# A change to a kernel

A Trainium2 kernel in raw Bass. Each change is traced through the code before it is run; then its result is given, and at the end why.

## The inputs

From the reference program:

~~~python
D_MODEL = 1024
BATCH = 1
SEQ = 512
DEPTH = 1
N_META = 16
POOL_WIDTH = D_MODEL // 2
POOL_WINDOWS = (2, 4, 8, 16)
POOL_GROUP = POOL_WIDTH // len(POOL_WINDOWS)
N_HEADS = 8
HEAD_DIM = 64
ATTN_WIDTH = N_HEADS * HEAD_DIM
Q_BLOCK = 128
RMS_EPS = 1e-6
IN_SIZES = (POOL_WIDTH, POOL_WIDTH, ATTN_WIDTH, ATTN_WIDTH, ATTN_WIDTH, ATTN_WIDTH, N_HEADS, D_MODEL, D_MODEL)
N_IN = 2 * POOL_WIDTH + 4 * ATTN_WIDTH + N_HEADS + 2 * D_MODEL
CHUNK = 64
TOKEN_BLOCK = 128
EPS = 1e-6
SB_HEADS = 8
SB_HEAD_DIM = 64
SB_WIDTH = SB_HEADS * SB_HEAD_DIM
MLA_HEADS = 8
MLA_NOPE_DIM = 64
MLA_ROPE_DIM = 32
MLA_QK_DIM = MLA_NOPE_DIM + MLA_ROPE_DIM
MLA_V_DIM = 64
MLA_Q_RANK = 384
MLA_KV_RANK = 256
MLA_WIDTH = MLA_HEADS * MLA_V_DIM
ROPE_THETA = 10000.0
MIX_WIDTH = SB_WIDTH + MLA_WIDTH
IN_SPLITS = (SB_WIDTH, 2 * SB_WIDTH, 3 * SB_WIDTH,
             3 * SB_WIDTH + MLA_Q_RANK,
             3 * SB_WIDTH + MLA_Q_RANK + MLA_KV_RANK)
PEER_HEADS = 8
PEER_N_KEYS = 128
def setup_inputs(seed=0):
    out = dict(first_inputs(seed))
    for name, value in second_inputs(seed + 1).items():
        if name != "x":
            out[name + "_2"] = value
    return out
def setup_inputs(seed=0):
    import zlib
    import numpy as np
    out = dict(_drawn_inputs(seed))
    spreads = {}
    factors = {'norm_g': 5.179,
     'attn_norm_2': 2.85,
     'cq_norm_2': 5.763,
     'ckv_norm_2': 3.749,
     'q_norm_2': 5.486,
     'k_norm_2': 6.265,
     'sb_out_norm_2': 5.436,
     'mla_out_norm_2': 5.411,
     'ffn_norm_2': 8.0,
     'peer_w_q_2': 5.318,
     'peer_sub_keys_2': 5.292,
     'peer_u_2': 5.856,
     'peer_v_2': 5.298}
    for name, (base, spread) in spreads.items():
        noise = np.random.default_rng([zlib.crc32(name.encode()), seed]).standard_normal(out[name].shape)
        drawn = base * np.exp(spread * noise) if base else spread * noise
        out[name] = __import__('jax').numpy.asarray(drawn.astype(out[name].dtype))
    for name, factor in factors.items():
        out[name] = (out[name] * factor).astype(out[name].dtype)
    return out
~~~

## The kernel

This version passes the check below. Parts that the changes do not touch are left out, as marked.

~~~python
from contextlib import ExitStack
from itertools import chain
import numpy as np
import concourse.bass as bass
from concourse import mybir
ALU = mybir.AluOpType
ACT = mybir.ActivationFunctionType
F32 = mybir.dt.float32
# ... lines 9 to 14 stand in the diff
T = 512
NT = T // P
META = 16
L = META + T
KC = D // P
H = 8
HD = 64
# ... lines 22 to 24 left out
BELOW = -3e38
CQ, CKV, ROPE = 384, 256, 32
LAT = CQ + CKV + ROPE
QK = 96
NK = 128
TOPK = 16
# ... lines 31 to 33 left out
TP2 = float(np.float32(np.round((TWO_PI - TP1) * 2**21) / 2**21))
TP3 = float(np.float32(TWO_PI - TP1 - TP2))
MAGIC = 1.5 * 2**23
G = 2
TG = NT // G
W = TG * P
LG = META + W
SLOTS = 5
SW = 2048
UNITS = 129
# ... lines 44 to 49 stand in the diff
def build(nc, a, out):
    ctx = ExitStack()
    with ctx:
        def sb(name, shape, dt=F32):
            return ctx.enter_context(nc.sbuf_tensor("sb_" + name, shape, dt))
        def sem(name):
            return ctx.enter_context(nc.semaphore(name))
# ... lines 57 to 72 left out
        angle = sb("angle", [P, 2, NT * ROPE // 2])
        posi = sb("posi", [P, NT], I32)
        posf = sb("posf", [P, NT])
        iota = sb("iota", [P, NK])
        utail = sb("utail", [P, CH, META])
        poolw = sb("poolw", [P, CH, P])
        f_w = sb("f_w", [P, KC, H])
        idx = sb("idx", [P, NT, H * TOPK], U32)
# ... lines 81 to 87 stand in the diff
            n = int(np.prod(shape))
            assert at + n <= AW, (at, n, AW)
            v = arena[:, at:at + n]
            if len(shape) == 2:
                v = v.rearrange("p (a b) -> p a b", a=shape[0])
            elif len(shape) == 3:
                v = v.rearrange("p (a b c) -> p a b c", a=shape[0], b=shape[1])
            return v
        at = 0
# ... lines 97 to 107 left out
        kT = cut(first_at, CH, L)
        vtok = cut(first_at + CH * L, NT, T)
        vmeta = cut(first_at + CH * L + NT * T, T)
        assert CH * L + NT * T + T <= at - first_at
# ... lines 112 to 129 stand in the diff
        za = cut(tb + KC * LG + CH * W, CH, W)
        zp = cut(tb + KC * LG + 2 * CH * W, CH, W)
        gates_at = tb + KC * LG + 3 * CH * W
        gate = cut(gates_at, 2, KC, W)
# ... lines 134 to 142 left out
        assert CH * LG + 5 * LG <= 3 * D
# ... lines 144 to 162 left out
        pq = cut(scratch + 8 * T + KC * P, 2, 4, P)
        assert max(scratch + 8 * T + KC * P + 8 * P, rows_at + 4 * H * QK + 2 * H * ROPE) <= layer_end
        early = [cut(layer_end + n * D, D) for n in range(EARLY_BUFS)]
        diag = poolw
# ... lines 167 to 173 stand in the diff
        x2r = cut(tb, TG, D)
        ostage = cut(tb + TG * D, D)
        last_scores = (UNITS - 5) % SLOTS
        gathered = list(early)
# ... lines 178 to 185 left out
        OVER = range(len(gathered), len(gathered) + (HALF * TG * P) // D - TG - 1)
# ... lines 187 to 189 left out
        w_landed = [sem(f"w_landed{i}") for i in range(SLOTS)]
        x_in = sem("x_in"); gain_in = sem("gain_in"); small_in = sem("small_in"); xres_in = sem("xres_in")
        grow_in = sem("grow_in"); consts = sem("consts"); pool_chain = sem("pool_chain")
        dense_done = sem("dense_done"); act_evac = sem("act_evac"); dve_evac = sem("dve_evac")
        act_chain = sem("act_chain"); dve_chain = sem("dve_chain")
        ss_done = sem("ss_done"); norm_rms = sem("norm_rms"); xn_done = sem("xn_done")
        tanh_done = sem("tanh_done"); pooled = sem("pooled"); decay_x = sem("decay_x")
        decay_ln = sem("decay_ln"); decay_done = sem("decay_done")
        s_done = sem("s_done"); max_done = sem("max_done"); exp_done = sem("exp_done")
        norm_done = sem("norm_done"); pT_done = sem("pT_done"); pT_copied = sem("pT_copied")
        pv_done = sem("pv_done"); y_done = sem("y_done"); merged_done = sem("merged_done")
        x1_done = sem("x1_done"); x1_ss = sem("x1_ss"); x1_rms = sem("x1_rms"); xn2_done = sem("xn2_done")
        rope_arg = sem("rope_arg"); trig_done = sem("trig_done")
        lat_ss = sem("lat_ss"); lat_rms = sem("lat_rms"); lat_norm = sem("lat_norm")
        row_sq = sem("row_sq"); rows_squared = sem("rows_squared"); row_rms = sem("row_rms")
        rope_done = sem("rope_done")
        osq_done = sem("osq_done"); og_done = sem("og_done"); oss_done = sem("oss_done")
        oms_done = sem("oms_done"); out_rms = sem("out_rms")
        s2_done = [sem("sb_scores"), sem("ml_scores")]; exp2_done = [sem("sb_exp"), sem("ml_exp")]
        ml_max = sem("ml_max"); ml_norm = sem("ml_norm")
        pT2_done = [sem("sb_pT"), sem("ml_pT")]; pT2_copied = [sem("sb_pT_copied"), sem("ml_pT_copied")]
        pv2_done = sem("pv2_done")
        z_abs = sem("z_abs"); sp_done = sem("sp_done"); zr_done = sem("zr_done")
# ... lines 213 to 219 stand in the diff
        acc_read = sem("acc_read"); out_sent = sem("out_sent")
        rank_ready = sem("rank_ready"); rank_mm = sem("rank_mm"); rank_copied = sem("rank_copied")
        pick_ones = sem("pick_ones"); pick_done = sem("pick_done"); pick_scaled = sem("pick_scaled"); pick_used = sem("pick_used"); spread_done = sem("spread_done")
        d_used = sem("d_used")
        tile_landed = {b: sem(f"tile{b}") for b in RING}
        plan, index = [], {}
        def group(tag, bank, by):
            index[tag] = len(plan)
# ... lines 228 to 233 left out
        def evac_count(tag):
            n = index[tag]
            by = plan[n][1]
            return evac_sem[by], sum(b == by for _, b in plan[:n + 1])
        def wait_evac(eng, tag):
            s, n = evac_count(tag)
            eng.wait_ge(s, n)
        def wait_group(eng, tag):
            eng.wait_ge(dense_done, index[tag] + 1)
        def bank(tag):
            return psum[:, plan[index[tag]][0], :]
        def wait_bank(pe, tag):
            n = index[tag]
            before = [m for m in range(n) if plan[m][0] == plan[n][0]]
            if before:
                by = plan[before[-1]][1]
                pe.wait_ge(evac_sem[by], sum(b == by for _, b in plan[:before[-1] + 1]))
        GATES = [(s, c) for s in range(2) for c in range(KC // 2)]
        before_attention, dense_a, dense_v = {}, {}, {}
        for g in range(G):
# ... lines 254 to 308 left out
            dense_a[g] = sum(b == "A" for _, b in plan)
            dense_v[g] = sum(b == "V" for _, b in plan)
        PREP = [("xT", 0), ("xT", 1), ("q", 0), ("q", 1), ("s", 0), ("q", 2), ("s", 1), ("q", 3), ("s", 2), ("s", 3)]
        NP = len(PREP)
# ... lines 313 to 371 left out
        def scores_of(t):
            if t % TG == 0:
                return sc
            if t < TG:
                return x1.rearrange("p a b -> p (a b)").rearrange("p (a b) -> p a b", b=P)
            return wring[:, last_scores, :].rearrange("p (a b) -> p a b", b=P)
# ... lines 378 to 386 left out
        CHUNKS = NT * H
        def head(kind, k, rows=range(TOPK)):
# ... lines 389 to 399 left out
        def beside_second(b):
            v0 = sum(vector_rows(m) for m in range(b))
            t0 = sum(tensor_rows(m) for m in range(b))
            return BY_VECTOR[v0:v0 + vector_rows(b)] + BY_TENSOR[t0:t0 + tensor_rows(b)]
        WITH_TILES = range(19, 25)
        LATER = [("u", k) for k in range(27, CHUNKS)] + [("v", 19)]
        LAST = range(20, CHUNKS)
        order_of_dmas = [row for k in range(EARLY_CHUNKS) for row in head("u", k)]
        order_of_dmas += [("d", i, 0) for i in range(NK)] + head("u", 16)
# ... lines 409 to 415 left out
        assert GATHERS == len(place) == CHUNKS * TOPK + (CHUNKS - EARLY_CHUNKS) * TOPK + NK
        LATE = EARLY_CHUNKS * TOPK
        ROWS = LATE + NK
# ... lines 419 to 422 left out
        for k in range(EARLY_CHUNKS, CHUNKS):
# ... lines 424 to 442 left out
        for n in range(GATHERS):
            b = buf(n)
            had[n] = seen.get(b)
            way = b, order_of_dmas[n][0] == "d"
            uses[way] = uses.get(way, 0) + 1
            count_of[n] = 16 * uses[way]
            seen[b] = n
        def wait_buffer(eng, n):
            b = buf(n)
            if had[n] is not None:
                kind, k, j = order_of_dmas[had[n]]
                if kind == "u":
                    eng.wait_ge(u_used, TOPK * k + j + 1)
                elif kind == "d":
                    eng.wait_ge(d_used, k + 1)
                else:
                    eng.wait_ge(vector_used if on_vector(k, j) else v_used, v_at[k, j] + 1)
            elif b in KEYS:
                eng.wait_ge(s2_done[0], NA * G)
                eng.wait_ge(s2_done[1], NA * G)
                eng.wait_ge(pv2_done, NA * G)
            elif b in RING:
# ... lines 465 to 473 stand in the diff
            for n, (src, _) in enumerate(units):
                if n >= SLOTS:
                    sp.wait_ge(*units[n - SLOTS][1])
# ... lines 477 to 485 left out
            sp.wait_ge(d_used, NK)
# ... lines 487 to 493 left out
        def _(gp):
            count = [0]
            def link(ins):
                count[0] += 1
                ins.then_inc(pool_chain, 1)
                gp.wait_ge(pool_chain, count[0])
# ... lines 500 to 503 left out
            for j in range(ROPE // 2):
                nc.gpsimd.memset(freq[:, j:j + 1], float(INV_FREQ[j]))
# ... lines 506 to 515 left out
            nc.gpsimd.iota(iota[:], [[1, NK]], base=0, channel_multiplier=0,
                           allow_small_or_imprecise_dtypes=True)
            link(nc.gpsimd.memset(masks[0:64, 2, 64:P], NEG))
            gp.sem_inc(consts, 1)
            def column(at, n, src):
                gp.dma_start(gains[:, at:at + n], src.rearrange("(c p) -> p c", p=P),
                             allow_slow_non_contiguous=True).then_inc(small_in, 16)
            gp.dma_start(f_w[:], chunks(w_in[:, F:F + H]), allow_slow_non_contiguous=True).then_inc(small_in, 16)
            gp.dma_start(gains[0:H, 40:41], a["b_forget"].rearrange("a h -> h a"),
                         allow_slow_non_contiguous=True).then_inc(small_in, 16)
            gp.dma_start(poolw[:], a["pool_w"][0].rearrange("g c d -> c g d")).then_inc(small_in, 16)
            column(GP, 4, a["pool_scale"][0])
            gp.dma_start(gain_row[:], a["final_norm_g"].partition_broadcast(P)).then_inc(small_in, 16)
            column(GA2, 8, a["attn_norm_2"][0])
            column(GC, 3, a["cq_norm_2"][0])
            column(GKV, 2, a["ckv_norm_2"][0])
            column(GSB, 4, a["sb_out_norm_2"][0])
            column(GML, 4, a["mla_out_norm_2"][0])
            gp.dma_start(posi[:], a["positions_2"].rearrange("a (t p) -> p (a t)", p=P),
# ... lines 535 to 544 stand in the diff
                table = a["peer_u_2" if kind == "u" else "peer_v_2"][0]
                t, at_ = k // H, (k % H) * TOPK + j
                nc.gpsimd.indirect_dma_start(gathered[buf(n)], None, table,
                                             bass.IndirectOffsetOnAxis(ap=idx[:, t, at_:at_ + 1], axis=0))\
# ... lines 549 to 551 left out
        def _(act):
            done = [0]
            count = [0]
            def link(ins):
                count[0] += 1
                ins.then_inc(act_chain, 1)
                act.wait_ge(act_chain, count[0])
            def freed(ins, tag):
                done[0] += 1
                assert evac_count(tag) == (act_evac, done[0]), tag
# ... lines 562 to 661 left out
            def first_output(g):
                if g:
                    act.wait_ge(x2_sent, 16 * TG)
                    act.wait_ge(p_xn, TG)
                    act.wait_ge(top_done, TG * H)
# ... lines 667 to 751 left out
            def evac_prep(t, n):
                kind, j = PREP[n]
                act.wait_ge(prep_mm, NP * t + n + 1)
                src = prep_ps(t, n).rearrange("p (a b) -> p a b", b=P)
                if kind == "s":
# ... lines 757 to 759 left out
                    elif t == 2:
                        act.wait_ge(top_done, H)
# ... lines 762 to 766 left out
                nc.scalar.copy(dst, src).then_inc(prep_evac, 1)
# ... lines 768 to 851 left out
            def exp_soft(k):
                t, c = divmod(k, H)
                cols = slice(c * TOPK, (c + 1) * TOPK)
                act.wait_ge(soft_in, k + 1)
                nc.scalar.activation(soft[:, t, cols], soft[:, t, cols], ACT.Exp,
                                     accum_out=pstat[:, 0, k:k + 1]).then_inc(soft_exp, 1)
            def gelu(k0, k1):
                t = k0 // H
                act.wait_ge(u_used, k1 * TOPK)
                cols = slice((k0 % H) * TOPK, (k0 % H + k1 - k0) * TOPK)
                nc.scalar.activation(coef[:, t, cols], coef[:, t, cols], ACT.Gelu).then_inc(gelu_done, k1 - k0)
# ... lines 863 to 873 left out
            def diagonals(k):
                t, c = divmod(k, H)
                act.wait_ge(coef_done, k + 1)
                for j in range(TOPK):
# ... lines 878 to 884 left out
                    yield
            def scaled(b):
                t, at_ = divmod(b % BUILDS * PICK, P)
                act.wait_ge(pick_ones, b + 1)
                for n in range(PICK):
                    last = nc.scalar.activation(pick_a[:, b % 2, n, :], pick_a[:, b % 2, n, :], ACT.Copy,
                                                scale=rank_t[:, 2 * TG + t, at_ + n:at_ + n + 1])
                last.then_inc(pick_scaled, 1)
            def spread(b):
                half, q = divmod(b, BUILDS)
                t, at_ = divmod(q * PICK, P)
                act.wait_ge(pick_used, b + 1)
                if half and q == 0:
                    act.wait_ge(d_used, HALF)
                nc.scalar.copy(dense_w[:, :, t, at_:at_ + PICK],
                               psum[:, 4 + b % 2, :].rearrange("p (s i) -> p i s", s=PICK)).then_inc(spread_done, 1)
            act.wait_ge(rank_mm, 1)
            nc.scalar.copy(rank_t[:, 0:2 * TG, :], psum[:, 4, :].rearrange("p (a b) -> p a b", b=P))\
                .then_inc(rank_copied, 1)
            act.wait_ge(rank_mm, 2)
            nc.scalar.copy(rank_t[:, 2 * TG:3 * TG, :], psum[:, 5, 0:TG * P].rearrange("p (a b) -> p a b", b=P))\
# ... lines 906 to 928 left out
            for k in range(24, CHUNKS - 1):
                exp_soft(k)
                gelu(k, k + 1)
            for k in LAST:
                if k == LAST[2]:
                    exp_soft(CHUNKS - 1)
                    gelu(CHUNKS - 1, CHUNKS)
# ... lines 936 to 938 left out
        def _(dve):
            done = [0]
            count = [0]
            def link(ins):
                count[0] += 1
                ins.then_inc(dve_chain, 1)
                dve.wait_ge(dve_chain, count[0])
            def freed(ins, tag):
                done[0] += 1
                assert evac_count(tag) == (dve_evac, done[0]), tag
                ins.then_inc(dve_evac, 1)
            def refine(r, total, n=1):
                rows_, w = r.shape
                t0, t1 = newton[0:rows_, 0, 0:w], newton[0:rows_, 1, 0:w]
                link(nc.vector.scalar_tensor_tensor(t0, total, n * EPS, r, ALU.add, ALU.mult))
                link(nc.vector.scalar_tensor_tensor(t1, t0, -0.5 / n, r, ALU.mult, ALU.mult))
                link(nc.vector.scalar_tensor_tensor(r, t1, 1.5, r, ALU.add, ALU.mult))
            routed = [0] * NT
# ... lines 957 to 1016 stand in the diff
                for j in range(TOPK):
                    n = place["u", k, j]
                    s = c * TOPK + j
                    dve.wait_ge(landed[buf(n)], count_of[n])
                    nc.vector.tensor_tensor_reduce(out=gathered[buf(n)], in0=gathered[buf(n)],
                                                   in1=xn[:, t % TG, :], scale=1.0, scalar=0.0, op0=ALU.mult,
                                                   op1=ALU.add, accum_out=coef[:, t, s:s + 1]).then_inc(u_used, 1)
                    yield
            def weigh(k):
                t, c = divmod(k, H)
                cols = slice(c * TOPK, (c + 1) * TOPK)
# ... lines 1028 to 1030 left out
                nc.vector.scalar_tensor_tensor(coef[:, t, cols], coef[:, t, cols], pstat[:, 1, k:k + 1],
                                               soft[:, t, cols], ALU.mult, ALU.mult).then_inc(coef_done, 1)
            def rows_of_tile(t):
                return x2r[:, t, :] if t < TG else x1[:, t % TG, :]
            def added(k):
                t, c = divmod(k, H)
                for j in range(TOPK):
# ... lines 1038 to 1045 left out
                    nc.vector.scalar_tensor_tensor(rows_of_tile(t), gathered[buf(n)], coef[:, t, s:s + 1],
                                                   rows_of_tile(t), ALU.mult, ALU.add).then_inc(vector_used, 1)
                    yield
            def finish(t):
                if t < TG:
                    dve.wait_ge(d_used, NK)
                    dve.wait_ge(x2_back, 16 * TG)
                else:
                    dve.wait_ge(v_used, sum(not on_vector(k, j) for k in range(EARLY_CHUNKS, H * t + H)
                                            for j in range(TOPK)))
                mine = sum(on_vector(k, j) for k in range(EARLY_CHUNKS, H * t + H) for j in range(TOPK))
                if t >= TG:
                    dve.wait_ge(vector_used, mine)
                if t:
                    dve.wait_ge(out_sent, 16 * t)
                rows_of = rows_of_tile(t)
                nc.vector.tensor_tensor(ostage[:], rows_of, sums_of(t).rearrange("p a b -> p (a b)"),
# ... lines 1063 to 1072 stand in the diff
                    yield from tops_of(H + 2 * k - 2, H + 2 * k - 1)
                    yield from dots(k)
                for k in range(1 + H // 2, 2 * H):
                    yield from dots(k)
                split()
                early_over[0] = True
                yield from tops_of(2 * H, 2 * H + 1)
                while not dense_over[0]:
                    yield
# ... lines 1082 to 1084 left out
                yield from tops_of(18, 19)
                for _ in first_rows:
                    pass
                beside = chain(*[dots(k) for k in U_FIRST])
                for b in range(BUILDS):
                    picks(b)
# ... lines 1091 to 1097 stand in the diff
                        if k == WITH_TILES[0] and j < 8:
                            next(pieces, None)
                        yield
                    weigh(k - LAG)
                for _ in pieces:
                    yield
                beside = chain(dots(25), added(SHARED), dots(26))
                for b in range(BUILDS):
                    picks(BUILDS + b)
                    for _ in range(vector_rows(b)):
# ... lines 1108 to 1114 stand in the diff
                        for _ in dots(k):
                            next(pieces, None)
                            yield
                        while k_w <= k - LAG:
                            weigh(k_w)
                            k_w += 1
                    else:
                        yield from added(k)
                for _ in pieces:
                    yield
                weigh(CHUNKS - 2)
                for k in LAST:
                    yield from added(k)
                    if k == LAST[2]:
                        weigh(CHUNKS - 1)
                    if k in (25, 26, 27):
                        finish(k - 25)
# ... lines 1132 to 1137 stand in the diff
                nc.vector.tensor_copy(rank[:], rank_u[:]).then_inc(rank_ready, 1)
            def picks(b):
                half, q = divmod(b, BUILDS)
                t, at_ = divmod(q * PICK, P)
# ... lines 1142 to 1145 left out
                first_, second_ = [rank_t[:, n * TG + t, at_:at_ + PICK].unsqueeze(2) for n in range(2)]
                nc.vector.tensor_tensor(pick_a[:, b % 2], first_.to_broadcast([P, PICK, HALF]),
                                        iota[:, HALF * half:HALF * (half + 1)].unsqueeze(1)
                                        .to_broadcast([P, PICK, HALF]), ALU.is_equal).then_inc(pick_ones, 1)
                nc.vector.tensor_tensor(pick_j[b % 2], second_.to_broadcast([P, PICK, NK]),
                                        iota[:].unsqueeze(1).to_broadcast([P, PICK, NK]), ALU.is_equal)\
# ... lines 1152 to 1168 left out
            def first_dense(g):
                dve.wait_ge(gain_in, 16)
                for c in (1, 3):
                    wait_group(dve, f"hT{g}{c}")
                    freed(nc.vector.tensor_tensor(hT[:, 2 * c:2 * c + 2, META:LG],
                                                  bank(f"hT{g}{c}").rearrange("p (a b) -> p a b", a=2),
                                                  gains[:, GN + 2 * c:GN + 2 * c + 2].unsqueeze(2)
                                                  .to_broadcast([P, 2, W]), ALU.mult), f"hT{g}{c}")
                if g == 0:
                    wait_group(dve, "hTm")
                    freed(nc.vector.tensor_tensor(hT[:, :, 0:META],
                                                  bank("hTm")[:, 0:P].rearrange("p (c m) -> p c m", c=KC),
                                                  gains[:, GN:GN + KC].unsqueeze(2).to_broadcast([P, KC, META]),
                                                  ALU.mult), "hTm")
                for c in range(2):
# ... lines 1184 to 1186 left out
                    freed(nc.vector.scalar_tensor_tensor(z, z, 1.0, bank(f"zp{g}{c}"), ALU.add, ALU.mult), f"zp{g}{c}")
# ... lines 1188 to 1193 left out
                freed(nc.vector.tensor_scalar(lf[0:H, 0, lo:LG], bank(f"f{g}")[0:H, 0:LG - lo], gains[0:H, 40:41], None,
                                              ALU.add), f"f{g}")
# ... lines 1196 to 1202 left out
                for c in range(CH):
                    src, left = uT[:, c, :], 0
                    for s in range(c + 1):
# ... lines 1206 to 1208 left out
                        link(nc.vector.tensor_tensor(dst[:, left:LG], src[:, left:LG], src[:, left - step:LG - step],
                                                     ALU.add))
                        src = dst
                    link(nc.vector.scalar_tensor_tensor(uT[:, c, META:LG], src[:, META:LG], 1.0 / (2 << c),
                                                        uT[:, c, META:LG], ALU.mult, ALU.subtract))
# ... lines 1214 to 1218 left out
                if g == 0:
                    nc.vector.tensor_tensor_scan(negc[:, 0:LG], lf[0:H, 1, :], lf[0:H, 0, :], 0.0, ALU.add,
                                                 ALU.subtract).then_inc(decay_done, 1)
# ... lines 1222 to 1224 left out
                else:
                    nc.vector.tensor_tensor_scan(negc[:, LG:L], lf[0:H, 1, META:LG], lf[0:H, 0, META:LG],
                                                 negc[:, LG - 1:LG], ALU.add, ALU.subtract).then_inc(decay_done, 1)
# ... lines 1228 to 1236 left out
                for c in range(2):
# ... lines 1238 to 1240 left out
                    freed(nc.vector.scalar_tensor_tensor(z, z, 1.0, bank(f"za{g}{c}"), ALU.add, ALU.mult), f"za{g}{c}")
            def first_attention(g):
# ... lines 1243 to 1249 left out
                def gated(n):
                    i, h = ATT[n]
                    dve.wait_ge(pv_done, n + 1)
                    cols = za[:, h // 2, (i % TG) * P:(i % TG + 1) * P]
                    nc.vector.tensor_tensor(cols, psum[:, 6, 0:P], cols, ALU.mult).then_inc(y_done, 1)
# ... lines 1255 to 1274 left out
            def first_output(g):
                for c in range(4):
# ... lines 1277 to 1285 left out
                    nc.vector.tensor_tensor(z[0], z[0], z[1], ALU.add).then_inc(merged_done, 1)
# ... lines 1287 to 1400 left out
            def second_attention(g):
# ... lines 1402 to 1410 left out
                def mean_squares(i):
                    dve.wait_ge(oss_done, CH * (i + 1))
                    nc.vector.tensor_reduce(stat[:, 80:82], psum[:, 6, 2 * P:2 * P + 2 * CH]
                                            .rearrange("p (a b) -> p a b", a=2), AX, ALU.add).then_inc(oms_done, 1)
                def combine(i, n):
# ... lines 1416 to 1422 left out
                    cols = x1[:, i % TG, 512 * e:512 * e + 512]
                    nc.vector.scalar_tensor_tensor(cols, psum[:, wo_bank(i, n), :], stat[:, 82 + kind:83 + kind],
                                                   cols, ALU.mult, ALU.add).then_inc(x2_added, 1)
# ... lines 1426 to 1438 left out
                for p in range(first, end):
# ... lines 1440 to 1454 left out
                    nc.vector.tensor_tensor(Pb2[:, 0, 0:w], z, suffix[:, 0:w], ALU.subtract).then_inc(zr_done, 1)
# ... lines 1456 to 1507 left out
        def _(pe):
# ... lines 1509 to 1512 left out
            def first_dense(g):
                if g == 0:
                    pe.wait_ge(consts, 1)
                else:
# ... lines 1517 to 1520 left out
                    pe.wait_ge(prep_evac, NP * TG * g)
# ... lines 1522 to 1597 left out
            def first_attention(g):
                first, end = NA * g, NA * g + NA
                for by in "AV":
                    pe.wait_ge(evac_sem[by], sum(b == by for _, b in plan[:before_attention[g]]))
# ... lines 1602 to 1779 left out
            def second_attention(g):
                first, end = NA * g, NA * g + NA
                def scores2(p):
# ... lines 1783 to 1787 left out
                    for kind in range(2):
# ... lines 1789 to 1791 left out
                        for part in range(i // TG + 1):
                            ks = (sk[part][lo:lo + HD, h // 2, :], mk[part][0:QK, h, :])[kind]
# ... lines 1794 to 1828 left out
                def project(i, n):
# ... lines 1830 to 1833 left out
                    elif n == 0:
                        pe.wait_ge(x2_added, 4 * i)
                        pe.wait_ge(prep_evac, NP * i)
# ... lines 1837 to 1847 left out
                def prepare(t, n):
                    kind, j = PREP[n]
                    base = NP * t
                    if t % TG < TG - 1:
                        if n:
                            pe.wait_ge(prep_evac, base + n)
                        else:
                            pe.wait_ge(x2_added, 4 * t + 4)
                    elif n >= 4:
                        pe.wait_ge(prep_evac, base + n - 3)
# ... lines 1858 to 1866 left out
                    elif kind == "q":
                        pe.wait_ge(prep_evac, base + 2)
# ... lines 1869 to 1874 left out
                    else:
                        pe.wait_ge(prep_evac, base + PREP.index(("q", j)) + 1)
                        for c in range(4):
                            h, half = divmod(4 * j + c, 2)
# ... lines 1879 to 1932 left out
            def dense(i):
                if i % HALF == 0:
                    pe.wait_ge(spread_done, BUILDS * (i // HALF + 1))
                if i == 0:
                    pe.wait_ge(prep_evac, NP * NT)
# ... lines 1938 to 1998 left out
~~~

## The check

Each version is built for the chip and then run in the instruction-level simulator with its race detector on. The run must end, and the outputs must be finite and agree with the reference within bounds. A version can fail by a data race, a semaphore race, a deadlock, NaN or inf, wrong values, a read of memory that it has not written, or a refusal by the build. The simulator fills memory that was never written with NaN and refuses most reads of bytes that still belong to an earlier tile.

## Change 1, to the kernel above

~~~diff
--- before.py
+++ after.py
@@ -9,6 +9,7 @@
 BF16 = mybir.dt.bfloat16
 U32 = mybir.dt.uint32
 I32 = mybir.dt.int32
+U16 = mybir.dt.uint16
 AX = mybir.AxisListType.X
 P = 128
 D = 1024
@@ -44,6 +45,9 @@
 EARLY_BUFS = 6
 EARLY_CHUNKS = 16
 LAG = 2
+EDGE = TOPK // 2
+SUMS = TOPK + (TOPK - 1) * EDGE
+ROUTES = 5
 HALF = NK // 2
 PICK = 8
 BUILDS = TG * P // PICK
@@ -81,7 +85,7 @@
         soft = sb("soft", [P, NT, H * TOPK])
         coef = sb("coef", [P, NT, H * TOPK])
         wring = sb("wring", [P, SLOTS, SW])
-        AW = nc.sbuf_bytes_remaining // 4 - 16
+        AW = nc.sbuf_bytes_remaining // 4
         arena = sb("arena", [P, AW])
         psum = ctx.enter_context(nc.psum_tensor("ps", [P, 8, 512], F32))
         def cut(at, *shape):
@@ -112,18 +116,20 @@
         skT_at = at
         skT = cut(at, 2 * H, P); at += 2 * H * P
         sc = cut(at, 2 * H, P); at += 2 * H * P
-        spare2 = cut(at, 2, P); at += 2 * P
-        cand = cut(at, 256)
-        cand2 = cut(at + 256, 256)
-        onehot = cut(at, 2, TOPK, TOPK); at += 512
-        tops = cut(at, 2, TOPK); at += 2 * TOPK
-        best = cut(at, TOPK); at += TOPK
-        topif = cut(at, 2, TOPK); at += 2 * TOPK
-        posf2 = cut(at, 2, TOPK); at += 2 * TOPK
-        idxf = cut(at, 3, TOPK); at += 3 * TOPK
-        topi = cut(at, 2, TOPK).bitcast(U32); at += 2 * TOPK
-        posn = cut(at, TOPK).bitcast(U32); at += TOPK
-        posab = cut(at, 2, TOPK).bitcast(U32); at += 2 * TOPK
+        spare2 = cut(at, 2, P)
+        cand2 = cut(at, 2, SUMS); at += 2 * SUMS
+        cand = cut(at, 2, SUMS); at += 2 * SUMS
+        onehot = cut(at, 2 * TOPK, TOPK); at += 2 * TOPK * TOPK
+        tops = cut(at, 4, TOPK); at += 4 * TOPK
+        best = cut(at, 2, TOPK); at += 2 * TOPK
+        topif = angle[:, 0, :].rearrange("p (a b) -> p a b", a=4)
+        posf2 = angle[:, 1, :].rearrange("p (a b) -> p a b", a=2)
+        digits = cut(at, 2, 2, TOPK); at += 4 * TOPK
+        idxf = cut(at, 2, 2, TOPK)
+        wide = cut(at, 2 * TOPK); at += 4 * TOPK
+        topi = cut(at, ROUTES, 2 * TOPK).bitcast(U16); at += ROUTES * 2 * TOPK
+        posn = cut(at, TOPK).bitcast(U16); at += TOPK
+        posab = cut(at, ROUTES, 2 * TOPK).bitcast(U16); at += ROUTES * 2 * TOPK
         tb = at
         hT = cut(tb, KC, LG)
         qT = cut(tb + KC * LG, CH, W)
@@ -167,7 +173,7 @@
         dense_w = cut(tb, HALF, TG, P)
         after = tb + HALF * TG * P
         pick_a = cut(after, 2, PICK, HALF)
-        rank_t = cut(after + 2 * PICK * HALF, 3 * TG, P)
+        rank_t = cut(skT_at + 2 * PICK * P, 3 * TG, P)
         pick_j = [cut(skT_at + n * PICK * P, PICK, P) for n in range(2)]
         rank = cut(after, 2, TG * H * TOPK)
         rank_u = cut(after + 2 * TG * H * TOPK, 2, TG * H * TOPK).bitcast(U32)
@@ -213,7 +219,7 @@
         wo_done = sem("wo_done"); x2_added = sem("x2_added"); x2_sent = sem("x2_sent"); x2_back = sem("x2_back")
         p_ss = sem("p_ss"); p_rms = sem("p_rms"); p_xn = sem("p_xn"); prep_mm = sem("prep_mm")
         prep_evac = sem("prep_evac"); soft_in = sem("soft_in"); soft_exp = sem("soft_exp")
-        idx_ready = sem("idx_ready"); top_done = sem("top_done")
+        idx_ready = sem("idx_ready"); top_done = sem("top_done"); places_done = sem("places_done")
         landed = [sem(f"gathered{i}") for i in range(NB)]
         u_used = sem("u_used"); v_used = sem("v_used"); vector_used = sem("vector_used"); gelu_done = sem("gelu_done")
         coef_done = sem("coef_done"); diag_done = sem("diag_done");
@@ -465,9 +471,12 @@
                 eng.wait_ge(prep_mm, NP * NT)
             elif b in SCORES:
                 eng.wait_ge(prep_mm, NP * NT)
-                eng.wait_ge(idx_ready, CHUNKS)
+                eng.wait_ge(top_done, CHUNKS)
             elif b in OVER:
                 eng.wait_ge(d_used, NK)
+        INDICES_AT = {0: (0, 1, 2, 3), 2: (4,), 3: (5,), 4: (6,), 5: (7,), 16: (8,), 18: (9,), 20: (10,), 21: (11, 12),
+                      23: (13, 14), 29: (15,)}
+        assert sum(INDICES_AT.values(), ()) == tuple(range(CHUNKS // 2))
         block = ctx.enter_context(nc.Block())
         @block.sync
         def _(sp):
@@ -535,10 +544,39 @@
                          allow_slow_non_contiguous=True).then_inc(small_in, 16)
             gp.dma_start(qk_gain[:, 0, :], a["q_norm_2"][0].partition_broadcast(P)).then_inc(small_in, 16)
             gp.dma_start(qk_gain[:, 1, :], a["k_norm_2"][0].partition_broadcast(P)).then_inc(small_in, 16)
+            def indices(m):
+                t, c = divmod(2 * m, H)
+                gp.wait_ge(places_done, m + 1)
+                nc.gpsimd.tensor_copy(topif.rearrange("p a b -> p (a b)"), topi[:, m % ROUTES, :])
+                link(nc.gpsimd.tensor_copy(posf2.rearrange("p a b -> p (a b)"), posab[:, m % ROUTES, :]))
+                block_, column_ = [posf2[:, n, :].rearrange("p (h r) -> p h r", h=2) for n in range(2)]
+                nc.gpsimd.tensor_scalar(digits[:, :, 0, :], block_, 1.0, 0.0, ALU.subtract, ALU.max)
+                link(nc.gpsimd.tensor_scalar(wide[:], posf2[:, 0, :], 1.0, float(EDGE), ALU.is_equal, ALU.mult))
+                link(nc.gpsimd.tensor_tensor(digits[:, :, 1, :], wide.rearrange("p (h r) -> p h r", h=2), column_,
+                                             ALU.add))
+                for h in range(2):
+                    link(nc.gpsimd.tensor_tensor(onehot[:], digits[:, h].rearrange("p a r -> p (a r)").unsqueeze(2)
+                                                 .to_broadcast([P, 2 * TOPK, TOPK]),
+                                                 iota[:, 0:TOPK].unsqueeze(1).to_broadcast([P, 2 * TOPK, TOPK]),
+                                                 ALU.subtract))
+                    link(nc.gpsimd.tensor_scalar(onehot[:], onehot[:], 0.0, None, ALU.is_equal))
+                    hot = onehot.rearrange("p (a r) b -> p a r b", a=2)
+                    link(nc.gpsimd.tensor_tensor(hot, hot, topif[:, 2 * h:2 * h + 2, :].unsqueeze(2)
+                                                 .to_broadcast([P, 2, TOPK, TOPK]), ALU.mult))
+                    for n in (8, 4, 2):
+                        link(nc.gpsimd.tensor_tensor(onehot[:, :, 0:n], onehot[:, :, 0:n], onehot[:, :, n:2 * n], ALU.add))
+                    link(nc.gpsimd.tensor_tensor(idxf[:, h].rearrange("p a r -> p (a r)").unsqueeze(2), onehot[:, :, 0:1],
+                                                 onehot[:, :, 1:2], ALU.add))
+                link(nc.gpsimd.tensor_scalar(idxf[:, :, 0, :], idxf[:, :, 0, :], float(NK), None, ALU.mult))
+                nc.gpsimd.tensor_tensor(idx[:, t, c * TOPK:(c + 2) * TOPK].rearrange("p (h r) -> p h r", h=2),
+                                        idxf[:, :, 0, :], idxf[:, :, 1, :], ALU.add).then_inc(idx_ready, 2)
             for n in range(GATHERS):
                 kind, k, j = order_of_dmas[n]
                 if kind == "d":
                     continue
+                if kind == "u" and j == 0:
+                    for m in INDICES_AT.get(k, ()):
+                        indices(m)
                 if kind == "u" and j == 0:
                     gp.wait_ge(idx_ready, k + 1)
                 wait_buffer(gp, n)
@@ -957,60 +995,69 @@
             dense_over = [False]
             early_over = [False]
             topped = [0]
-            def prep_top(k):
-                t, h = divmod(k, H)
-                dve.wait_ge(prep_evac, NP * t + PREP.index(("s", h // 2)) + 1)
-                scores = [scores_of(t)[:, 2 * h + half, :] for half in range(2)]
-                for half in range(2):
-                    last = nc.vector.max(tops[:, half, 0:8], scores[half])
+            def prep_pair(m):
+                t, j = divmod(m, H // 2)
+                dve.wait_ge(prep_evac, NP * t + PREP.index(("s", j)) + 1)
+                if m >= ROUTES:
+                    dve.wait_ge(idx_ready, 2 * (m - ROUTES) + 2)
+                scores = [scores_of(t)[:, 4 * j + q, :] for q in range(4)]
+                ti = topi[:, m % ROUTES, :].rearrange("p (a b) -> p a b", a=4)
+                pn = posn.rearrange("p (a b) -> p a b", a=2)
+                for q in range(4):
+                    last = nc.vector.max(tops[:, q, 0:8], scores[q])
                 link(last)
-                for half in range(2):
-                    nc.vector.max_index(topi[:, half, 0:8], tops[:, half, 0:8], scores[half])
+                yield
+                for q in range(4):
+                    nc.vector.max_index(ti[:, q, 0:8], tops[:, q, 0:8], scores[q])
                 yield
                 for half in range(2):
-                    last = nc.vector.match_replace(spare2[:, half, :], tops[:, half, 0:8], scores[half], BELOW)
-                last.then_inc(top_done, 1)
-                dve.wait_ge(top_done, k + 1)
-                for half in range(2):
-                    last = nc.vector.max(tops[:, half, 8:16], spare2[:, half, :])
+                    for q in range(2):
+                        last = nc.vector.match_replace(spare2[:, q, :], tops[:, 2 * half + q, 0:8],
+                                                       scores[2 * half + q], BELOW)
+                    if half:
+                        last.then_inc(top_done, 2)
+                        dve.wait_ge(top_done, 2 * m + 2)
+                    else:
+                        link(last)
+                    for q in range(2):
+                        last = nc.vector.max(tops[:, 2 * half + q, 8:16], spare2[:, q, :])
+                    link(last)
+                    yield
+                    for q in range(2):
+                        last = nc.vector.max_index(ti[:, 2 * half + q, 8:16], tops[:, 2 * half + q, 8:16],
+                                                   spare2[:, q, :])
+                    link(last)
+                pairs_ = tops.rearrange("p (h c) b -> p h c b", c=2)
+                nc.vector.tensor_tensor(cand[:, :, 0:TOPK], pairs_[:, :, 0, 0:1].to_broadcast([P, 2, TOPK]),
+                                        pairs_[:, :, 1, :], ALU.add)
+                link(nc.vector.tensor_tensor(cand[:, :, TOPK:SUMS].rearrange("p h (a b) -> p h a b", b=EDGE),
+                                             pairs_[:, :, 0, 1:TOPK].unsqueeze(3).to_broadcast([P, 2, TOPK - 1, EDGE]),
+                                             pairs_[:, :, 1, 0:EDGE].unsqueeze(2)
+                                             .to_broadcast([P, 2, TOPK - 1, EDGE]), ALU.add))
+                yield
+                for h in range(2):
+                    last = nc.vector.max(best[:, h, 0:8], cand[:, h, :])
+                link(last)
+                for h in range(2):
+                    nc.vector.max_index(pn[:, h, 0:8], best[:, h, 0:8], cand[:, h, :])
+                yield
+                for h in range(2):
+                    last = nc.vector.match_replace(cand2[:, h, :], best[:, h, 0:8], cand[:, h, :], BELOW)
+                link(last)
+                for h in range(2):
+                    last = nc.vector.max(best[:, h, 8:16], cand2[:, h, :])
                 link(last)
                 yield
-                link(nc.vector.tensor_tensor(cand.rearrange("p (a b) -> p a b", a=TOPK),
-                                             tops[:, 0, :].unsqueeze(2).to_broadcast([P, TOPK, TOPK]),
-                                             tops[:, 1, :].unsqueeze(1).to_broadcast([P, TOPK, TOPK]), ALU.add))
-                link(nc.vector.max(best[:, 0:8], cand))
-                for half in range(2):
-                    nc.vector.max_index(topi[:, half, 8:16], tops[:, half, 8:16], spare2[:, half, :])
-                yield
-                nc.vector.max_index(posn[:, 0:8], best[:, 0:8], cand)
-                link(nc.vector.match_replace(cand2, best[:, 0:8], cand, BELOW))
-                link(nc.vector.max(best[:, 8:16], cand2))
-                yield
-                nc.vector.tensor_copy(topif[:], topi[:])
-                link(nc.vector.max_index(posn[:, 8:16], best[:, 8:16], cand2))
-                cols = slice(h * TOPK, (h + 1) * TOPK)
-                nc.vector.tensor_tensor(soft[:, t, cols], best[:], best[:, 0:1].to_broadcast([P, TOPK]),
-                                        ALU.subtract).then_inc(soft_in, 1)
-                nc.vector.tensor_scalar(posab[:, 0, :], posn[:], 4, None, ALU.logical_shift_right)
-                link(nc.vector.tensor_scalar(posab[:, 1, :], posn[:], TOPK - 1, None, ALU.bitwise_and))
-                link(nc.vector.tensor_copy(posf2[:], posab[:]))
-                yield
-                for half in range(2):
-                    last = nc.vector.tensor_tensor(onehot[:, half], posf2[:, half, :].unsqueeze(2)
-                                                   .to_broadcast([P, TOPK, TOPK]),
-                                                   iota[:, 0:TOPK].unsqueeze(1).to_broadcast([P, TOPK, TOPK]), ALU.is_equal)
+                for h in range(2):
+                    last = nc.vector.max_index(pn[:, h, 8:16], best[:, h, 8:16], cand2[:, h, :])
                 link(last)
-                for half in range(2):
-                    last = nc.vector.tensor_tensor(onehot[:, half], onehot[:, half], topif[:, half, :].unsqueeze(1)
-                                                   .to_broadcast([P, TOPK, TOPK]), ALU.mult)
-                link(last)
-                yield
-                link(nc.vector.tensor_reduce(idxf[:, 0:2, :].rearrange("p a b -> p (a b)"),
-                                             onehot.rearrange("p a b c -> p (a b) c"), AX, ALU.add))
-                link(nc.vector.scalar_tensor_tensor(idxf[:, 2, :], idxf[:, 0, :], float(NK), idxf[:, 1, :], ALU.mult,
-                                                    ALU.add))
-                nc.vector.tensor_copy(idx[:, t, cols], idxf[:, 2, :]).then_inc(idx_ready, 1)
-                topped[0] += 1
+                cols = soft[:, t, 2 * j * TOPK:(2 * j + 2) * TOPK].rearrange("p (h r) -> p h r", h=2)
+                nc.vector.tensor_tensor(cols, best[:], best[:, :, 0:1].to_broadcast([P, 2, TOPK]),
+                                        ALU.subtract).then_inc(soft_in, 2)
+                ab = posab[:, m % ROUTES, :].rearrange("p (a b) -> p a b", a=2)
+                nc.vector.tensor_scalar(ab[:, 0, :], posn[:], 3, None, ALU.logical_shift_right)
+                nc.vector.tensor_scalar(ab[:, 1, :], posn[:], EDGE - 1, None, ALU.bitwise_and).then_inc(places_done, 1)
+                topped[0] += 2
                 yield
             def dots(k):
                 t, c = divmod(k, H)
@@ -1063,10 +1110,10 @@
                                         ALU.add).then_inc(acc_read, 1)
             def experts():
                 def tops_of(*ks):
-                    for k in ks:
-                        while k % H >= routed[k // H]:
+                    for k in ks[::2]:
+                        while k % H + 1 >= routed[k // H]:
                             yield
-                        yield from prep_top(k)
+                        yield from prep_pair(k // 2)
                 yield from tops_of(*range(H))
                 yield from dots(0)
                 for k in range(1, 1 + H // 2):
@@ -1091,7 +1138,7 @@
                     if b == 1:
                         weigh(V_FIRST)
                     next(beside)
-                pieces = tops_of(*range(20, 29))
+                pieces = tops_of(*range(20, 30))
                 for k in WITH_TILES:
                     for j, _ in enumerate(dots(k)):
                         next(pieces, None)
@@ -1108,7 +1155,7 @@
                         next(beside)
                 for _ in beside:
                     pass
-                pieces = tops_of(*range(29, CHUNKS))
+                pieces = tops_of(*range(30, CHUNKS))
                 k_w = 23
                 for kind, k in LATER:
                     if kind == "u":
@@ -1132,6 +1179,7 @@
                 finish(NT - 1)
             def split():
                 dve.wait_ge(u_used, LATE)
+                dve.wait_ge(idx_ready, EARLY_CHUNKS)
                 both = idx[:, 0:TG, :].rearrange("p a b -> p (a b)")
                 nc.vector.tensor_scalar(rank_u[:, 0, :], both, 7, None, ALU.logical_shift_right)
                 link(nc.vector.tensor_scalar(rank_u[:, 1, :], both, NK - 1, None, ALU.bitwise_and))
~~~

### Trace

1. Hunks in order.
 - U16, EDGE=8, SUMS=16+15*8=136, ROUTES=5.
 - AW gains 16 words.
 - Router scratch is laid out again. `spare2` and `cand2` share bytes, `wide` and `idxf` share bytes, and `topif`/`posf2` move into `angle`. `topi`, `posn` and `posab` become U16, and two of them get five slots.
 - `rank_t` moves to `skT_at + 2048`.
 - New semaphore `places_done`.
 - The SCORES wait becomes `top_done` 32.
 - Pool gets `indices(m)`, which now raises `idx_ready` by 2.
 - `prep_top` becomes `prep_pair`.
 - `tops_of` steps by pairs, and one of its ranges now ends at 30, where the next begins.
 - `split` waits `idx_ready` 16.

2. Space. The old router area from spare2 is 256+512+32+16+32+32+48+32+16+32 = 1008 words. The new one is 272+272+512+64+32+64+64+160+16+160 = 1616. That is 608 words more, against 16 words gained in AW and 768 words of `rank_t` moved away. The arena's total depends on left-out lines, so no sum can be formed. Some risk remains.

3. Are 136 candidates enough? With sorted lists, sum (i,j) can be in the top 16 only if (i+1)(j+1) <= 16. Row 0 keeps 16 columns and each row i>=1 needs j<=7, so the set is complete. Decoding by `>>3` and `&7`: position 5 gives block 0, digit max(-1,0)=0, column 5. Position 12 gives block 1, digit 0, column 4+8. Position 16 gives block 2, digit 1, column 0. Position 135 gives block 16, digit 15, column 7. All are right.

4. Shapes. `topi` is [P,5,32] words, or [P,5,64] in U16; `a=4` gives 16 each. `posn` is 32 U16 entries, two heads of 16. `posab` splits into two parts of 32. `topif` takes 4*16=64 words, matching `NT * ROPE // 2`=64. `posf2` is [P,2,32]. `onehot` is [P,32,16]; folds 8, 4, 2 and the last add of columns 0 and 1 sum all sixteen. `hot` multiplies rank part a by `topif[2h+a]`, so a=0 is the first key. The index is first*128+second, at most 16383, exact in fp32. No Pool operand lies in PSUM.

5. Do shared bytes collide? `spare2` is last read by `max_index` in the second half, followed by `link(last)`, before `cand2` is written. The read of `cand2` by the last `max_index` is linked too, so the next pair may overwrite it. `wide` is read by the linked add before `idxf` is written. The previous call's final add reads `idxf`, and two linked or chained copies come before `wide` is written again. `angle` was used in forming the rope argument. Whether it is read again in group 1 lies in left-out lines.

6. The five slots. Pair m waits for `idx_ready` 2(m-5)+2. Pair 5 waits for 2 (indices(0)), pair 8 for 8, pair 15 for 22 (indices(10)). Pool raises 2 per call after reading both slots, so reuse is ordered.

7. Can Pool and Vector deadlock? Before u0, Pool runs indices 0..3, which need pairs 0..3; these precede dots(0). At k=2 it needs pair 4, emitted before dots(1); k=3, 4, 5 need pairs 5, 6, 7, emitted before dots(2), dots(3), dots(4). `split` needs 16, which calls 0..7 give. Later, pair 10 starts beside dots(19). A pair has eight yields and chunk 19 gives 16+8=24 steps, so pairs 10, 11, 12 end there, in time for k=21. Chunk 20 gives 16 steps for pairs 13 and 14, in time for k=23. Pair 15 takes eight steps of the first `LATER` chunk, 27, before k=29. No cycle appears.

8. `top_done`. It rises by 2 after both `match_replace` halves; the earlier `max_index` reads precede it in Vector's order. ACT's wait for `H` before refilling `sc` at t==2 covers pairs 0..3. Gathers into SCORES wait for count 32, which comes from pair 15 and so follows every `picks` on Vector. ACT's `scaled(b)` reads `rank_t` too; its order against those gathers is in left-out lines.

9. Now `rank_t`. `skT` takes 2*8*128=2048 words, so `skT_at + 2 * PICK * P` is the start of `sc`. `rank_t` takes 6*128=768 words: `sc` slots 0..5. `scores_of(2)` returns `sc`. Pair 8 reads slots 0..3, pair 9 slots 4..7, pairs 10 and 11 slots 8..15. The last two miss `rank_t`. Pairs 8 and 9 overlap it.

10. Who orders those reads before ACT's writes? The writes are `act.wait_ge(rank_mm, 1)` then a copy to slots 0..3, and `act.wait_ge(rank_mm, 2)` then a copy to slots 4 and 5. Neither has a wait on `top_done`. On Vector, `split()` raises `rank_ready` before `tops_of(2 * H, 2 * H + 1)`, and `tops_of(18, 19)` comes later still, after `while not dense_over[0]`. So `rank_ready` says nothing about pair 8 or 9. In the old layout this freedom was harmless, since `rank_t` had its own words at `after + 1024`.

11. Could another chain close it? PE's rank transposes are in left-out lines. The data need of the first ones is `rank_ready`, and their PSUM banks 4 and 5 need earlier evacuations. Score evacuation for t=3 goes to `wring`, so it need not wait for pair 9. The waits of `exp_soft` would order it only if chunks 18 and 19 came before the rank copy; the printed stream shows only chunks from 24 on after it. `picks` protects Vector's later reads of `rank_t`, not the earlier reads of `sc`. No printed line orders pair 9's `max`, `max_index` and `match_replace` on slots 4 and 5 before ACT's second copy. The Trainium skill's architecture page says engines run in parallel and are ordered only by semaphores.

12. Weighing. Arithmetic, slots and progress hold. Remaining unseen risks are the arena total and `angle`. The strongest finding is `rank_t` laid over live scores of tile 2 without an added wait on ACT. A hidden transitive wait on PE could save it. The forecast is a data race between ACT's copy into `rank_t` and Vector's pair 9 reads of `sc`.

Verdict before the run: it fails with a data race (chance of passing: 40 in 100).

### Result

The version was refused by the build.

~~~text
AssertionError: tensor_tensor on nc.gpsimd: an integer add needs in0, in1 and out of one dtype, got dt.float32, dt.float32 and dt.uint32 (neuron-cc: NCC_EBIR028 "Integer TensorTensor operation add requires matching dtypes for all operands"); convert first, or use nc.vector.tensor_tensor
  line 2045, in kernel: build(nc, aps, out)
  line 502, in build: @block.gpsimd
  line 579, in _: indices(m)
  line 571, in indices: nc.gpsimd.tensor_tensor(idx[:, t, c * TOPK:(c + 2) * TOPK].rearrange("p (h r) -> p h r", h=2),
~~~

## Trying a fix

The message names the last `nc.gpsimd.tensor_tensor` of `indices(m)`. Both its inputs, the slices 0 and 1 of `idxf`, are float32, while its output is a slice of `idx`, declared U32. The build takes the add for an integer one and wants a single dtype for in0, in1 and out. The change set this off: before it, Vector's `scalar_tensor_tensor` left first*128+second in float32 and a separate `tensor_copy` wrote `idx`. Step 4 checked shapes and exactness, not these dtypes. A repair can keep the sum in float32, wait for it, and convert with a copy that carries the `idx_ready` increment. Integer inputs would instead need two conversions. The other printed Pool adds, into `digits`, `onehot` and `idxf`, are float32 throughout.

~~~diff
--- before.py
+++ after.py
@@ -569,6 +569,7 @@
                                                  onehot[:, :, 1:2], ALU.add))
                 link(nc.gpsimd.tensor_scalar(idxf[:, :, 0, :], idxf[:, :, 0, :], float(NK), None, ALU.mult))
-                nc.gpsimd.tensor_tensor(idx[:, t, c * TOPK:(c + 2) * TOPK].rearrange("p (h r) -> p h r", h=2),
-                                        idxf[:, :, 0, :], idxf[:, :, 1, :], ALU.add).then_inc(idx_ready, 2)
+                link(nc.gpsimd.tensor_tensor(idxf[:, :, 0, :], idxf[:, :, 0, :], idxf[:, :, 1, :], ALU.add))
+                nc.gpsimd.tensor_copy(idx[:, t, c * TOPK:(c + 2) * TOPK].rearrange("p (h r) -> p h r", h=2),
+                                      idxf[:, :, 0, :]).then_inc(idx_ready, 2)
             for n in range(GATHERS):
                 kind, k, j = order_of_dmas[n]
~~~

The add now has one dtype, `link` makes its result complete before the copy reads it, and the copy converts whole numbers up to 16383, which float32 holds exactly. No space or semaphore total changes beyond one more `pool_chain` count, which `link` tracks. The arena assertions run before the Pool block, so they already held. The main remaining risk is the overlap of steps 9 to 11: ACT may write `rank_t` while pair 8 or 9 still reads `sc`. Chance of passing: 42 in 100.

The patched version failed with a data race.

~~~text
RaceCondition: Single-core race (core 0)
WRITE(sb_arena) without proper synchronization with prior op READ(sb_arena) which is DVE instruction #1590, but this WRITE is only synchronized with DVE instructions through #1553.
Prior Instruction I-9485 : DVE MatchReplace out=[dt.float32@sb_arena_set+18432:[[37872, 128], [1, 128]]] in=[dt.float32@sb_arena_set+19488:[[37872, 128], [1, 8]], dt.float32@sb_arena_set+16896:[[37872, 128], [1, 128]]] imm_value=-3e+38 
Current Instruction I-5842 : ACT TensorCopy wait:S[rank_mm]>=2 out=[dt.float32@sb_arena_set+16896:[[37872, 128], [1, 256]]] in=[dt.float32@ps_set+2560:[[4096, 128], [1, 256]]]  update:S[rank_copied]++1
~~~

### A second try, on top of the first

The first fault is gone; another that it hid now shows. Steps 9 to 11 found it. ACT's second copy, the one with `rank_mm` at 2, writes 256 words from 16896, which are `sc` slots 4 and 5. The prior read is the MatchReplace of `tops` at 19488 into `spare2` at 18432: the start of `sc` is therefore 16384, and its input at 16896 is slot 4, read by pair 9. ACT is ordered only through Vector's instruction 1553, and that read is 1590. Pair 9 raises `top_done` to 20 after its last score read, which also follows pair 8, so one wait ahead of both copies suffices. Step 8 left the other end open: whether gathers into SCORES buffers could overwrite `rank_t` while `scaled(b)` still reads it lies in left-out lines. If they could, they would need all 2*BUILDS increments of `pick_scaled`.

~~~diff
--- before.py
+++ after.py
@@ -473,4 +473,5 @@
                 eng.wait_ge(prep_mm, NP * NT)
                 eng.wait_ge(top_done, CHUNKS)
+                eng.wait_ge(pick_scaled, 2 * BUILDS)
             elif b in OVER:
                 eng.wait_ge(d_used, NK)
@@ -938,4 +939,5 @@
                 nc.scalar.copy(dense_w[:, :, t, at_:at_ + PICK],
                                psum[:, 4 + b % 2, :].rearrange("p (s i) -> p i s", s=PICK)).then_inc(spread_done, 1)
+            act.wait_ge(top_done, H * TG + H // 2)
             act.wait_ge(rank_mm, 1)
             nc.scalar.copy(rank_t[:, 0:2 * TG, :], psum[:, 4, :].rearrange("p (a b) -> p a b", b=P))\
~~~

The count is 16+4=20, so ACT writes neither part of `rank_t` before pairs 8 and 9 have read `sc`. Pair 9 comes before every `picks` and needs only `idx_ready` 10 and tile 2's scores, so no printed line makes a cycle. The second wait asks for 64 increments that must precede any safe reuse of those words. A left-out line could still make ACT's earlier wait a deadlock, or hide a race on `angle`; progress looks more likely. Chance of passing: 68 in 100.

The patched version passed the check.

The pass confirms that the `top_done` count of 20 is reached and that the two faults shown are gone; it confirms the `pick_scaled` count of 64 only if a gather takes the SCORES branch, which left-out lines decide; the patched version was not run on a chip. The patch cures the race. One wait ahead of both copies orders more than needed: the first copy overlaps only pair 8, so it need not wait for pair 9. The second try said that pair 9 needs only `idx_ready` 10 and the scores of tile 2. That holds for the waits inside `prep_pair`; in Vector's order pair 9 also stands behind pair 8 and behind `split()`, which waits for `u_used` at `LATE` and for `idx_ready` 16. That SCORES buffers reach `rank_t` is a guess at left-out lines; no run tested the `pick_scaled` wait alone.

## Why change 1 failed

Two rules decide the case. The first comes from the build's message: an integer add on Pool, as this one with its uint32 output, needs one dtype for in0, in1 and out. The rule did not reach the old code, which formed the index on Vector.

The second holds between engines: a write over bytes that another engine reads needs a wait that covers the read. `rank_ready` is raised in `split()`, before the last reads of those scores are issued, so it cannot cover them. Separate words for `rank_t` made that harmless before the change.

On a chip. The build refuses this version, so no program exists and nothing reaches a chip.

The trace in hindsight. Step 4 missed the refusal. It checked shapes and the range of the index, then closed operand legality with "No Pool operand lies in PSUM". The dtypes of the final add were never set side by side, although `idx = sb("idx", [P, NT, H * TOPK], U32)` and the F32 default of the arena both show the mix.

Steps 9 to 12 found the second fault. The second run bore them out, down to the engines, the pair and the second copy. The verdict named that race as the first failure, but the build stopped before it could show. The patched version keeps `rank_t` over `sc` and supplies the missing wait.

Step 8 asked about the order of `scaled(b)` against the gathers and left it open. No run settles whether the wait added for it was needed.

Steps 2 and 5 named the arena total and `angle` as risks; the pass shows neither at fault in the patched version.

To carry over. When elementwise work moves from Vector to Pool, write down the dtype of in0, in1 and out for each `tensor_tensor` add, especially one that now writes directly to an integer tile where a separate copy used to convert. When a tile moves onto bytes that another engine still reads, find the wait that covers the last read, and add it if there is none.
